# A change to a kernel

A Trainium2 kernel in Tile. Each change is traced through the code before it is run; then its result is given, and at the end why.

## The inputs

From the reference program:

~~~python
D_MODEL = 1024
BATCH = 1
SEQ = 256
DEPTH = 2
DIFF_QK_DIM = 64
DIFF_V_DIM = 2 * DIFF_QK_DIM
N_DIFF_HEADS = (D_MODEL // 2) // DIFF_V_DIM
DIFF_WIDTH = N_DIFF_HEADS * DIFF_V_DIM
SG_GROUP_DIM = 128
N_SG_GROUPS = (D_MODEL // 2) // SG_GROUP_DIM
SG_WIDTH = N_SG_GROUPS * SG_GROUP_DIM
MIX_WIDTH = DIFF_WIDTH + SG_WIDTH
CHUNK = 128
QK_COLS = N_DIFF_HEADS * 2 * DIFF_QK_DIM
IN_COLS = 2 * QK_COLS + DIFF_WIDTH + 2 * SG_WIDTH
ROPE_THETA = 10000.0
Q_BLOCK = 128
N_EXPERT_GROUPS = 4
EXPERTS_PER_GROUP = 8
N_EXPERTS = N_EXPERT_GROUPS * EXPERTS_PER_GROUP
TOP_K_IN_GROUP = 2
D_EXPERT = 512
DEEPNORM_ALPHA = (2.0 * DEPTH) ** 0.25
DEEPNORM_BETA = (8.0 * DEPTH) ** -0.25
LN_EPS = 1e-5
ADA_SCALE = 0.1
kernel_name = "hymba_diffattn_sgmlp_hmoe_deepnorm"
~~~

The reference program's inputs, by name, type and shape:

~~~text
x: float32 [1, 256, 1024]
c: float32 [1, 1024]
w_ada: float32 [2, 1024, 6144]
b_ada: float32 [2, 6144]
w_in: float32 [2, 1024, 2560]
lambda_q1: float32 [2, 64]
lambda_k1: float32 [2, 64]
lambda_q2: float32 [2, 64]
lambda_k2: float32 [2, 64]
subln_g: float32 [2, 128]
sg_ln_g: float32 [2, 4, 128]
sg_ln_b: float32 [2, 4, 128]
w_spatial: float32 [2, 4, 128, 128]
b_spatial: float32 [2, 4, 128]
w_out: float32 [2, 1024, 1024]
ln1_g: float32 [2, 1024]
ln1_b: float32 [2, 1024]
w_group: float32 [2, 1024, 4]
b_group: float32 [2, 4]
w_router: float32 [2, 4, 1024, 8]
b_router: float32 [2, 4, 8]
w_gate: float32 [2, 32, 1024, 512]
w_up: float32 [2, 32, 1024, 512]
w_down: float32 [2, 32, 512, 1024]
ln2_g: float32 [2, 1024]
ln2_b: float32 [2, 1024]
~~~

## The kernel

This version passes the check below. Parts that the changes do not touch are left out, as marked.

~~~python
import math
from contextlib import ExitStack
import concourse.bass as bass
import concourse.tile as tile
from concourse import mybir
from concourse._compat import with_exitstack
F32 = mybir.dt.float32
BF16 = mybir.dt.bfloat16
I32 = mybir.dt.int32
AF = mybir.ActivationFunctionType
ALU = mybir.AluOpType
AX = mybir.AxisListType
PSUM = bass.MemoryType.PSUM
P = 128
SLOTS = 64
RING = 17
UNCOND = 4
EPS = 1e-5
LNEXP = "natural_log_exp_and_others"
OFF = 1024.0
@with_exitstack
def kernel_body(
    ctx: ExitStack,
    tc: tile.TileContext,
    x, c, w_ada, b_ada, w_in, lambda_q1, lambda_k1, lambda_q2, lambda_k2, subln_g,
    sg_ln_g, sg_ln_b, w_spatial, b_spatial, w_out, ln1_g, ln1_b, w_group, b_group,
    w_router, b_router, w_gate, w_up, w_down, ln2_g, ln2_b, rope_cos, rope_sin,
    out,
):
    nc = tc.nc
    V, S, G, T = nc.vector, nc.scalar, nc.gpsimd, nc.tensor
    L = w_in.shape[0]
    D = x.shape[2]
    NT = x.shape[1]
    NTC = NT // P
    KD = D // P
    DE = w_gate.shape[3]
    KF = DE // P
    NE = w_gate.shape[1]
    NG = w_group.shape[2]
    EG = NE // NG
    NQ = NE // 4
    H = 4
    ALPHA = (2.0 * L) ** 0.25
    HALF = D // 2
    ctx.enter_context(tc.manual_schedule())
    ring = ctx.enter_context(tc.tile_pool(name="ring", bufs=1))
    const = ctx.enter_context(tc.tile_pool(name="const", bufs=1))
    small = ctx.enter_context(tc.tile_pool(name="small", bufs=2))
    rows = ctx.enter_context(tc.tile_pool(name="rows", bufs=1))
    pa = ctx.enter_context(tc.tile_pool(name="pa", bufs=2, space=PSUM))
    py = ctx.enter_context(tc.tile_pool(name="py", bufs=4, space=PSUM))
    pm = ctx.enter_context(tc.tile_pool(name="pm", bufs=2, space=PSUM))
    stream = []
    def add(key, src):
        stream.append((key, src))
    def add_k(keys_srcs):
        for hf in range(2):
            for key, w in keys_srcs:
                add(key + (hf,), w.rearrange("(p k) f -> p k f", k=KD)[:, 4 * hf:4 * hf + 4, :])
    def add_ada(l, qs):
        add_k([(("ada", l, q), w_ada[l][:, q * 512:(q + 1) * 512]) for q in qs])
    def add_in(l, secs):
        for s in secs:
            add_k([(("in", l, s), w_in[l][:, s * 512:(s + 1) * 512])])
    def add_out(l):
        for hf in (1, 0):
            for h in range(2):
                add(("out", l, h, hf), w_out[l][hf * 512:(hf + 1) * 512, h * 512:(h + 1) * 512]
                    .rearrange("(k p) f -> p k f", p=P))
    def add_experts(l):
        for e in range(0, NE, 2):
            for nm, w in (("gate", w_gate), ("up", w_up)):
                add_k([((nm, l, e + j), w[l, e + j]) for j in (0, 1)])
            for h in range(2):
                for j in (0, 1):
                    add(("down", l, e + j, h), w_down[l, e + j][:, h * 512:(h + 1) * 512]
                        .rearrange("(k p) f -> p k f", p=P))
    Q_, K_, V_, U_, VS_ = 0, 1, 2, 3, 4
    for l in range(L):
        if l == 0:
            for q in range(4):
                add_ada(0, [q])
            add_in(l, [Q_])
        if l > 0:
            add_ada(l, [4, 5])
            add_in(l, [Q_])
        add_in(l, [K_, VS_, U_, V_])
        if l + 1 < L:
            add_ada(l, [4, 5])
            add_ada(l + 1, [0, 1, 2, 3])
        add_out(l)
        add_ada(l, [6, 7, 8, 9])
        add_ada(l, [10, 11])
        add_experts(l)
    slots = [ring.tile([P, 4 * 512], F32, tag=f"w{i}", name=f"w{i}") for i in range(RING)]
    held = {}
    counts = {}
    done_keys = set()
    pos = {"issued": 0, "done": 0}
    def pump(limit=RING):
        while pos["issued"] < len(stream) and pos["issued"] - pos["done"] < limit:
            key, src = stream[pos["issued"]]
            v = slots[pos["issued"] % RING].rearrange("p (k f) -> p k f", k=4)
            e = key[2] if key[0] in ("gate", "up", "down") else -1
            if e >= UNCOND and len(key) == 4:
                n = nc.values_load(counts[key[1]][0:1, e:e + 1], engines=[mybir.EngineType.SP],
                                   min_val=0, max_val=NT)
                nc.sync.dma_start(v, src, cond=n > 0)
            else:
                nc.sync.dma_start(v, src)
            held[key] = v
            pos["issued"] += 1
    def done(*keys):
        done_keys.update(keys)
        while pos["done"] < len(stream) and stream[pos["done"]][0] in done_keys:
            held.pop(stream[pos["done"]][0])
            pos["done"] += 1
        pump()
    class Work:
        def __init__(self, name, sizes):
            self.stack, self.sizes, self.name = ExitStack(), sizes, name
            self.pool = self.stack.enter_context(tc.tile_pool(name=name, bufs=1))
        def tile(self, shape, dt, tag, name, bufs=None):
            return self.pool.tile(shape, dt, tag=tag, name=f"{name}_{self.name}", bufs=bufs or self.sizes.get(tag, 1))
    def front_pool(l):
        return Work(f"front{l}", {"t2": 3, "aT": 2})
    def moe_pool(l):
        return Work(f"moe{l}", {"XT": 3})
    cT = const.tile([P, KD], F32, name="cT")
    nc.sync.dma_start(cT, c.rearrange("o (p k) -> (o p) k", k=KD))
    X = const.tile([P, NTC, KD, P], F32, name="X")
    fp = front_pool(0)
    xin = fp.tile([P, NTC, D], F32, tag="hT", name="xin")
    def Xn(tci, half=None):
        v = X[:, tci] if half is None else X[:, tci, :, half * 64:(half + 1) * 64]
        return v.rearrange("t k p -> t p k")
    badac = const.tile([P, L, 6, KD], F32, name="badac")
    nc.sync.dma_start(badac, b_ada.rearrange("l (s p k) -> p l s k", s=6, k=KD))
    cos = const.tile([P, NTC, 32], F32, name="cos")
    nc.sync.dma_start(cos, rope_cos.rearrange("(c p) f -> p c f", p=P))
    sin = const.tile([P, NTC, 32], F32, name="sin")
    nc.sync.dma_start(sin, rope_sin.rearrange("(c p) f -> p c f", p=P))
    pump(6)
    for tci in range(NTC):
        nc.sync.dma_start(xin[:, tci, :], x[0, tci * P:(tci + 1) * P, :])
    ident = const.tile([P, P], F32, name="ident")
    G.memset(ident, 0.0)
    G.affine_select(ident, ident, pattern=[[-1, P]], base=0, channel_multiplier=1,
                    compare_op=ALU.not_equal, fill=1.0)
    identb = const.tile([P, P], BF16, name="identb")
    V.tensor_copy(identb, ident)
    maskb = const.tile([P, P], BF16, name="maskb")
    G.memset(maskb, 0.0)
    G.affine_select(maskb, maskb, pattern=[[-1, P]], base=0, channel_multiplier=1,
                    compare_op=ALU.is_ge, fill=-3.0e37)
    onesb = const.tile([P, P], BF16, name="onesb")
    G.memset(onesb, 1.0)
    upper = const.tile([P, P], BF16, name="upper")
    G.memset(upper, 1.0)
    G.affine_select(upper, upper, pattern=[[1, P]], base=0, channel_multiplier=-1,
                    compare_op=ALU.is_gt, fill=0.0)
    iota = const.tile([P, SLOTS], F32, name="iota")
    G.iota(iota, pattern=[[1, SLOTS]], base=-int(OFF), channel_multiplier=0,
           allow_small_or_imprecise_dtypes=True)
    desc = const.tile([P, 8], F32, name="desc")
    G.iota(desc, pattern=[[-1, 8]], base=8, channel_multiplier=0, allow_small_or_imprecise_dtypes=True)
    onec = const.tile([P, 1], F32, name="onec")
    G.memset(onec, 1.0)
    dma = nc.sync.dma_start
    lncol = const.tile([P, 4, L, KD], F32, name="lncol")
    assert L == 2
    R_LN1G, R_LN1B, R_LN2G, R_LN2B, R_ADA, R_SG, R_BS, R_RT, NROW = 0, 2, 4, 6, 8, 12, 14, 15, 16
    rw3 = const.tile([P, D], BF16, name="rw3")
    pick3 = const.tile([P, 32], BF16, name="pick3")
    pick = const.tile([P, 32], F32, name="pick")
    V.tensor_tensor(pick, ident[:, 0:32], ident[:, 64:96], op=ALU.add)
    V.tensor_tensor(pick3, pick, ident[:, 96:128], op=ALU.add)
    rws = const.tile([NROW, 1], F32, name="rws")
    G.memset(rws, ALPHA)
    for r in (R_LN2G + L - 1, R_LN2B + L - 1):
        G.affine_select(rws, rws, pattern=[[0, 1]], base=-r, channel_multiplier=1,
                        compare_op=ALU.not_equal, fill=1.0)
    G.affine_select(rws, rws, pattern=[[0, 1]], base=R_ADA - 1, channel_multiplier=-1,
                    compare_op=ALU.is_ge, fill=1.0)
    fold = const.tile([P, NG + NE], F32, name="fold")
    V.tensor_tensor(fold, ident[:, 0:NG + NE], ident[:, 64:64 + NG + NE], op=ALU.add)
    sublnc = const.tile([P, L], F32, name="sublnc")
    selg = const.tile([P, 2], F32, name="selg")
    for i in range(2):
        V.tensor_tensor(selg[:, i:i + 1], ident[:, 64 * i:64 * i + 1], ident[:, 64 * i + 32:64 * i + 33], op=ALU.add)
    wrs = [const.tile([P, KD, NG + NE], F32, name=f"wr{l}") for l in range(L)]
    lam = const.tile([P, L], F32, name="lam")
    stage = {}
    def lam_init(l):
        return 0.8 - 0.6 * math.exp(-0.3 * l)
    def load_spatial(l, fp):
        wsp = fp.tile([P, 4, P], F32, tag="t2", name=f"wsp{l}")
        (dma if l == 0 else G.dma_start)(wsp, w_spatial[l].rearrange("g t s -> t g s"))
        stage["w", l] = wsp
    def spatial_T(l, fp):
        wsp = stage.pop(("w", l))
        G.affine_select(wsp, wsp, pattern=[[0, 4], [-1, P]], base=0, channel_multiplier=1,
                        compare_op=ALU.is_ge, fill=0.0)
        ps = pm.tile([P, 4, P], F32, tag="m", name=f"wTps{l}")
        for g in range(4):
            T.transpose(ps[:, g, :], wsp[:, g, :], ident)
        wT = fp.tile([P, 4, P], F32, tag="wT", name=f"wT{l}")
        V.tensor_copy(wT, ps)
        return wT
    def setup_loads(fp):
        rw = fp.tile([NROW, D], F32, tag="zu", name="rw")
        stage["rw"] = rw
        V.memset(rw, 0.0)
        dma(rw[R_LN1G:R_LN1G + L], ln1_g)
        dma(rw[R_LN1B:R_LN1B + L], ln1_b)
        dma(rw[R_LN2G:R_LN2G + L], ln2_g)
        dma(rw[R_LN2B:R_LN2B + L], ln2_b)
        dma(rw[R_ADA:R_ADA + 2 * L], b_ada.rearrange("l (h s d) -> (l h) s d", h=2, s=3)[:, 2, :])
        dma(rw[R_SG:R_SG + L, 0:512], sg_ln_g.rearrange("l g f -> l (g f)"))
        dma(rw[R_SG:R_SG + L, 512:1024], sg_ln_b.rearrange("l g f -> l (g f)"))
        dma(rw[R_BS:R_BS + 1], b_spatial.rearrange("(o l) g t -> o (l g t)", o=1))
        dma(sublnc, subln_g.rearrange("l (p o) -> p l o", o=1))
        rb = rw[R_RT:R_RT + 1, 0:L * (NG + NE)].rearrange("o (l n) -> o l n", l=L)
        dma(rb[:, :, 0:NG], b_group.rearrange("(o l) g -> o l g", o=1))
        dma(rb[:, :, NG:], b_router.rearrange("(o l) g e -> o l (g e)", o=1))
        gst = fp.tile([1, 2, 2, L * 64], F32, tag="gr", name="lamst")
        lst = [gst[:, i] for i in range(2)]
        for i, w in enumerate((lambda_q1, lambda_k1, lambda_q2, lambda_k2)):
            dma(lst[i // 2][:, i % 2, :], w.rearrange("(o l) f -> o (l f)", o=1))
        stage["lam"] = lst
        load_spatial(0, fp)
        for i, w in enumerate((ln1_g, ln1_b, ln2_g, ln2_b)):
            dma(lncol[:, i], w.rearrange("l (p k) -> p l k", k=KD))
        for l in range(L):
            st = fp.tile([P, 3 * P], F32, tag="aT", name=f"rst{l}")
            rg = st[:, 0:KD * NG].rearrange("p (k g) -> p k g", g=NG)
            dma(rg, w_group[l].rearrange("(p k) g -> p k g", k=KD))
            G.tensor_copy(wrs[l][:, :, 0:NG], rg)
            rr = st[:, P:P + KD * NE].rearrange("p (g k e) -> p g k e", g=NG, e=EG)
            dma(rr, w_router[l].rearrange("g (p k) e -> p g k e", k=KD))
            G.tensor_copy(wrs[l][:, :, NG:].rearrange("p k (g e) -> p g k e", g=NG), rr)
    def setup_compute():
        lst = stage.pop("lam")
        sm = const.tile([1, 2, L], F32, name="lamsm")
        for i in range(2):
            V.tensor_tensor(lst[i][:, 0, :], lst[i][:, 0, :], lst[i][:, 1, :], op=ALU.mult)
            V.tensor_reduce(sm[:, i, :], lst[i][:, 0, :].rearrange("o (l f) -> o l f", l=L), axis=AX.X, op=ALU.add)
        ex = const.tile([1, 2, L], F32, name="lamex")
        S.activation(ex, sm, AF.Exp)
        lr = const.tile([1, L], F32, name="lamrow")
        V.tensor_tensor(lr, ex[:, 1, :], ex[:, 0, :], op=ALU.subtract)
        for l in range(L):
            V.tensor_scalar_add(lr[:, l:l + 1], lr[:, l:l + 1], -lam_init(l))
        ps = pm.tile([P, 512], F32, tag="m", name="lamps")
        T.matmul(ps[:, 0:L], onec[0:1, :].to_broadcast([1, P]), lr, start=True, stop=True)
        V.tensor_copy(lam, ps[:, 0:L])
    def split_rows(fp):
        rw = stage.pop("rw")
        V.tensor_scalar_mul(rw, rw, rws)
        four = fp.tile([NROW, 4, 32], F32, tag="t2", name="four")
        V.tensor_copy(four, ident[0:NROW, 0:32].unsqueeze(1).to_broadcast([NROW, 4, 32]))
        for c0 in (0, 512):
            sl = slice(c0, c0 + 512)
            ps = pm.tile([P, 512], F32, tag="m", name="rwps")
            T.matmul(ps, four.rearrange("r a b -> r (a b)"), rw[:, sl],
                     start=True, stop=True)
            V.tensor_copy(rw3[:, sl], ps)
            r1 = fp.tile([P, 512], F32, tag="t2", name="rwr")
            V.tensor_tensor(r1, ps, rw3[:, sl], op=ALU.subtract)
            V.tensor_copy(rw3[64:P, sl], r1[64:P])
            V.tensor_tensor(r1[96:P], r1[96:P], rw3[96:P, sl], op=ALU.subtract)
            V.tensor_copy(rw3[96:P, sl], r1[96:P])
    def spread(ps, r, c0, n, start, stop):
        T.matmul(ps, pick3[:, r:r + 1].to_broadcast([P, ps.shape[0]]), rw3[:, c0:c0 + n], start=start, stop=stop)
    csl = const.tile([P, KD], F32, name="csl")
    S.activation(csl, cT, AF.Silu)
    def cs(k):
        return csl[:, k:k + 1].to_broadcast([P, 32])
    S.preload_act_table_set(LNEXP)
    modc = const.tile([P, L, 4, KD], F32, name="modc")
    def ada_add(l, first, raw):
        src = 0 if first == 0 else 3
        V.tensor_tensor(modc[:, l, first:first + 2, :], raw, badac[:, l, src:src + 2, :], op=ALU.add)
    def ada_cols(l, first, base, pool):
        ps = pa.tile([P, 512], F32, tag="a", name=f"ada{l}_{base}")
        for k in range(KD):
            for j in range(4):
                T.matmul(ps[32 * j:32 * j + 32], cs(k), held["ada", l, base + j, k // 4][:, k % 4, :],
                         start=(k == 0), stop=(k == KD - 1))
            if k % 4 == 3:
                done(*[("ada", l, base + j, k // 4) for j in range(4)])
        r = pool.tile([P, 512], F32, tag="t2", name=f"adar{l}_{first}")
        S.copy(r, ps)
        raw = small.tile([P, 2, KD], F32, tag="adaraw", name=f"adaraw{l}_{first}")
        for k0 in (0, 4):
            tp = pm.tile([64, 4, 2, 2, 32], F32, tag="m", name="adaT")
            for k in range(4):
                T.transpose(tp[:, k].rearrange("p w h c -> p (w h c)"), r[:, k0 + k::KD], ident)
            for h in range(2):
                V.tensor_copy(raw[64 * h:64 * h + 64, :, k0:k0 + 4].rearrange("p w k -> p k w"),
                              tp[:, :, :, h, 0])
        ada_add(l, first, raw)
    def ada_cols_first(l, first, base, pool, x_in):
        raw = small.tile([P, 2, KD], F32, tag="adaraw", name=f"adaraw{l}_{first}")
        for q in range(4):
            ps = pa.tile([P, 512], F32, tag="a", name=f"ada{l}_{base}_{q}")
            for hf in range(2):
                w = held["ada", l, base + q, hf]
# ... lines 310 to 313 left out
            r = pool.tile([P, 512], F32, tag="t2", name=f"adar{l}_{first}_{q}")
# ... lines 315 to 318 left out
            for k0 in (0, 4):
                tp = pm.tile([64, 4, 4, 32], F32, tag="m", name="adaT")
# ... lines 321 to 324 left out
    def gate_sum(l, base, which):
        ps = pa.tile([P, 512], F32, tag="a", name=f"gate{l}_{base}")
        for i in range(2):
            spread(ps[64 * i:64 * i + 32], R_ADA + 2 * l + which // 3, i * 512, 512, True, False)
        for k in range(0, KD, 2):
# ... lines 330 to 335 left out
            if k % 4 == 2:
                done(*[("ada", l, base + i, k // 4) for i in range(2)])
        return ps
    def gate_copy(l, which, ps, pool, tag="t2"):
        r = pool.tile([P, 512], F32, tag=tag, name=f"gr{l}_{which}")
        S.copy(r, ps)
        return r
    def gate_finish(full, r):
        for h in range(2):
            ps2 = pm.tile([P, 512], F32, tag="m", name="gtps")
            T.matmul(ps2, selg[:, h:h + 1].to_broadcast([P, P]), r, start=True, stop=True)
            S.activation(full[:, h * 512:(h + 1) * 512], ps2, AF.Identity, bias=onec)
    def rescale_step(h, r, op):
        ps = pm.tile([P, 512], F32, tag="m", name="rsps")
        spread(ps, r, h * 512, 512, True, True)
        for tci in range(NTC):
            V.tensor_tensor(Xn(tci, h), Xn(tci, h), ps.rearrange("t (p k) -> t p k", k=KD), op=op)
    def rescale(rg, rb):
        for h in range(2):
            rescale_step(h, rg, ALU.mult)
            rescale_step(h, rb, ALU.add)
    def affine_cols(l, sub):
        gc = small.tile([P, KD], F32, tag=f"gc{sub}", name=f"gc{l}_{sub}")
        bc = small.tile([P, KD], F32, tag=f"bc{sub}", name=f"bc{l}_{sub}")
        sh, sc = modc[:, l, 2 * sub, :], modc[:, l, 2 * sub + 1, :]
        V.tensor_scalar_add(gc, sc, 1.0)
        if sub == 0 and l == 0:
            V.tensor_copy(bc, sh)
            return gc, bc
        g, b = (lncol[:, 0, l], lncol[:, 1, l]) if sub else (lncol[:, 2, l - 1], lncol[:, 3, l - 1])
        V.tensor_tensor(bc, b, gc, op=ALU.mult)
        V.tensor_tensor(bc, bc, sh, op=ALU.add)
        V.tensor_tensor(gc, gc, g, op=ALU.mult)
        return gc, bc
    def rstd_of(dst, v, scale, shape, nm, meanwhile=None):
        ve = small.tile(shape, F32, tag="rs_v" + nm, name="rsv")
        V.tensor_scalar(ve, v, scale, EPS, op0=ALU.mult, op1=ALU.add)
        y = small.tile(shape, F32, tag="rs_y" + nm, name="rsy")
# ... lines 374 to 377 left out
        t = small.tile(shape, F32, tag="rs_t" + nm, name="rst")
        if shape[1] == 1:
            V.scalar_tensor_tensor(t, y, ve, y, op0=ALU.mult, op1=ALU.mult)
        else:
            V.tensor_tensor(t, y, y, op=ALU.mult)
            V.tensor_tensor(t, t, ve, op=ALU.mult)
        V.tensor_scalar(t, t, -0.5, 1.5, op0=ALU.mult, op1=ALU.add)
        V.tensor_tensor(dst, y, t, op=ALU.mult)
    def mean_rstd(st):
        mv = small.tile([P, 2], F32, tag="mv", name="mv")
        V.bn_aggr(mv, st)
        rs = small.tile([P, 1], F32, tag="rs", name="rs")
        rstd_of(rs, mv[:, 1:2], 1.0, [P, 1], "ln")
        return mv[:, 0:1], rs
    def normalise(tci):
        st = small.tile([P, 2, 6], F32, tag="bnst", name="bnst")
        flat = X[:, tci].rearrange("t k p -> t (k p)")
        for h in range(2):
            V.bn_stats(st[:, h, :], flat[:, h * 512:(h + 1) * 512])
        mu, rs = mean_rstd(st)
        V.tensor_scalar(flat, flat, mu, rs, op0=ALU.subtract, op1=ALU.mult)
    def normalise_psum(tci, ps, st):
        V.bn_stats(st[:, 1, :], ps[1])
        mu, rs = mean_rstd(st)
        nm = small.tile([P, 1], F32, tag="nm", name="nm")
        V.scalar_tensor_tensor(nm, mu, -1.0, rs, op0=ALU.mult, op1=ALU.mult)
        S.activation(Xn(tci, 1), ps[1].rearrange("t (p k) -> t p k", k=KD), AF.Identity, scale=rs, bias=nm)
        V.tensor_scalar(Xn(tci, 0), ps[0].rearrange("t (p k) -> t p k", k=KD), mu, rs,
                        op0=ALU.subtract, op1=ALU.mult)
    def make_hT(dst_k, gc, bc, tci):
        for kk in range(0, KD, 4):
            ps = pm.tile([P, 4, P], F32, tag="m", name="hTps")
            for k in range(4):
                T.transpose(ps[:, k, :], X[:, tci, kk + k, :], ident)
            for i in range(4):
                k = kk + i
                dst = dst_k(k)[:, tci * P:(tci + 1) * P]
                if kk == 0:
                    V.tensor_scalar(dst, ps[:, i, :], gc[:, k:k + 1], bc[:, k:k + 1], op0=ALU.mult, op1=ALU.add)
                else:
                    S.activation(dst, ps[:, i, :], AF.Identity, scale=gc[:, k:k + 1], bias=bc[:, k:k + 1])
    def mixing(l, fp, y_prev, sts):
        hT = fp.tile([P, KD, NT], F32, tag="hT", name="hT")
        def section(l, s, tci):
            ps = pa.tile([P, 512], F32, tag="a", name=f"sec{l}_{s}_{tci}")
            for k in range(KD):
                T.matmul(ps, hT[:, k, tci * P:(tci + 1) * P], held["in", l, s, k // 4][:, k % 4, :],
                         start=(k == 0), stop=(k == KD - 1))
                if tci == NTC - 1 and k % 4 == 3:
                    done(("in", l, s, k // 4))
            return ps
        gc, bc = affine_cols(l, 0)
        if l > 0:
# ... lines 431 to 441 left out
        qk = fp.tile([P, 2, H, NT], F32, tag="qk", name="qk")
        rq = {}
        def rope(ps, which, tci):
            pv = ps.rearrange("t (m h f) -> t m h f", h=2, f=32)
            a = fp.tile([P, 8, 2, 32], F32, tag="t2", name="ropea")
            b = fp.tile([P, 8, 2, 32], F32, tag="t2", name="ropeb")
# ... lines 448 to 456 left out
        def qk_T(which, tci):
            a = rq.pop((which, tci))
            ps = pm.tile([P, H, P], F32, tag="m", name="qkTps")
            for h in range(H):
                T.transpose(ps[:, h, :], a[:, h * P:(h + 1) * P], ident)
            S.copy(qk[:, which, :, tci * P:(tci + 1) * P], ps)
        zv = fp.tile([P, NTC, 512], F32, tag="zv", name="zv")
        def vs_part(tci):
            ps = section(l, VS_, tci)
            S.activation(zv[:, tci, :], ps, AF.Gelu)
        def vs_stats():
            mv = small.tile([P, NTC, 4, 2], F32, tag="sgmv", name="sgmv")
            for tci in range(NTC):
                for g in range(4):
                    st = small.tile([P, 6], F32, tag="sgst", name="sgst")
                    V.bn_stats(st, zv[:, tci, g * P:(g + 1) * P])
                    V.bn_aggr(mv[:, tci, g, :], st)
            rs = small.tile([P, NTC, 4], F32, tag="sgrs", name="sgrs")
            rstd_of(rs.rearrange("p c g -> p (c g)"), mv[:, :, :, 1].rearrange("p c g -> p (c g)"), 1.0,
                    [P, NTC * 4], "sg")
            return mv, rs
        def vs_norm(mv, rs):
            for tci in range(NTC):
                for g in range(4):
                    z = zv[:, tci, g * P:(g + 1) * P]
                    V.tensor_scalar(z, z, mv[:, tci, g, 0:1], rs[:, tci, g:g + 1], op0=ALU.subtract, op1=ALU.mult)
            for c0, op in ((0, ALU.mult), (512, ALU.add)):
                ps = pm.tile([P, 512], F32, tag="m", name="sgps")
                spread(ps, R_SG + l, c0, 512, True, True)
                for tci in range(NTC):
                    V.tensor_tensor(zv[:, tci, :], zv[:, tci, :], ps, op=op)
        kcols = [(0, P), (P, 3 * P)]
        es = {}
        def scores(h):
            s_ps = [py.tile([P, 512], F32, tag="s", name=f"s{h}_{m}") for m in range(2)]
# ... lines 492 to 499 left out
            mx = small.tile([P, 2, 2], F32, tag="mx", name="mx")
            e = fp.tile([P, 2, 3 * P], F32, tag="t2", name=f"e{h}")
            sm = small.tile([P, 2, 2], F32, tag="smx", name="smx")
# ... lines 503 to 521 left out
        def a_T(h):
            e = es.pop(h)
            ps = pm.tile([P, 3, P], F32, tag="m", name="aTps")
            for i in range(3):
                T.transpose(ps[:, i, :], e[:, 0, i * P:(i + 1) * P], ident)
            t = fp.tile([P, 3, P], F32, tag="aT", name=f"aT{h}")
            V.tensor_copy(t, ps)
            aTs[h] = t
        def att(h):
            vh = slice(h * P, (h + 1) * P)
            t = aTs.pop(h)
            T.matmul(ovs[0][:, h, :], t[:, 0, :], vv[:, 0, vh], start=True, stop=True)
            T.matmul(ovs[1][:, h, :], t[:, 1, :], vv[:, 0, vh], start=True, stop=False)
            T.matmul(ovs[1][:, h, :], t[:, 2, :], vv[:, 1, vh], start=False, stop=True)
        def att_norm(ov, qc):
            ss = small.tile([P, H], F32, tag="attss", name="attss")
            at = fp.tile([P, H, P], F32, tag="t2", name=f"at{qc}")
            for h in range(H):
                S.activation(at[:, h, :], ov[:, h, :], AF.Square, accum_out=ss[:, h:h + 1])
            rs = small.tile([P, H], F32, tag="attrs", name="attrs")
            rstd_of(rs, ss, 1.0 / P, [P, H], "at")
            V.tensor_tensor(at, ov, rs.unsqueeze(2).to_broadcast([P, H, P]), op=ALU.mult)
            return at
        def att_T(qc, at):
            ps = pm.tile([P, H, P], F32, tag="m", name="attT")
            for h in range(H):
                T.transpose(ps[:, h, :], at[:, h, :], ident)
            V.tensor_scalar(cat[:, :, qc * P:(qc + 1) * P], ps, sublnc[:, l:l + 1], 1.0 - lam_init(l),
                            op0=ALU.mult, op1=ALU.mult)
        def spatial(wT):
            for n in range(NTC):
                ps = py.tile([P, 512], F32, tag="s", name="mix")
                spread(ps, R_BS, l * 512, 512, True, True)
                for g in range(4):
                    T.matmul(ps[:, g * P:(g + 1) * P], zv[:, n, g * P:(g + 1) * P], wT[:, g, :],
                             start=False, stop=True, skip_group_check=True)
                zn = zu[:, :, n * P:(n + 1) * P]
                V.tensor_tensor(zn, zn, ps.rearrange("c (g t) -> c g t", g=4), op=ALU.mult)
        def u_part(g):
            ps = pa.tile([P, 512], F32, tag="a", name=f"u{g}")
            for k in range(KD):
                T.matmul(ps[:, 0:NT], held["in", l, U_, k // 4][:, k % 4, g * P:(g + 1) * P], hT[:, k, :],
                         start=(k == 0), stop=(k == KD - 1))
                if g == 3 and k % 4 == 3:
                    done(("in", l, U_, k // 4))
            S.activation(zu[:, g, :], ps[:, 0:NT], AF.Gelu)
# ... lines 568 to 573 left out
        zu = fp.tile([P, 4, NT], F32, tag="zu", name="zu")
# ... lines 575 to 586 left out
        if l > 0:
            for h in range(2):
                for r, op in ((R_LN2G, ALU.mult), (R_LN2B, ALU.add)):
                    ps = pm.tile([P, 512], F32, tag="m", name="rsps")
                    spread(ps, r + l - 1, h * 512, 512, True, True)
                    row = fp.tile([P, 512], F32, tag="t2", name="rsrow")
# ... lines 593 to 605 left out
        vv = fp.tile([P, NTC, 512], F32, tag="zv", name="vv")
# ... lines 607 to 612 left out
        ovs = [py.tile([P, 512], F32, tag="s", name=f"att{qc}").rearrange("t (h d) -> t h d", h=H) for qc in range(NTC)]
        cg = fp.tile([P, 2, D], F32, tag="hT", name="cg")
# ... lines 615 to 627 left out
        def wo(tci, h, hf):
            w = held["out", l, h, hf]
            if hf == 1:
                o_ps[tci].append(py.tile([P, 512], F32, tag="s", name=f"wo{tci}{h}"))
            for kk in range(4):
                T.matmul(o_ps[tci][h], (cat, zu)[hf][:, kk, tci * P:(tci + 1) * P], w[:, kk, :],
                         start=(hf == 1 and kk == 0), stop=(hf == 0 and kk == 3))
            if tci == NTC - 1:
                done(("out", l, h, hf))
# ... lines 637 to 648 left out
    def residual(tci, h, ps, gt, pool):
        t = pool.tile([P, 512], F32, tag="t2", name="res")
        V.tensor_tensor(t, ps, gt[:, h * 512:(h + 1) * 512], op=ALU.mult)
        xv = Xn(tci, h)
        V.tensor_tensor(xv, xv, t.rearrange("t (p k) -> t p k", k=KD), op=ALU.add)
    def one_hot_max(lg, n, nm):
        shape = [P, NTC, n]
        m = small.tile([P, NTC, 1], F32, tag="ohm" + nm, name="ohm" + nm)
        V.tensor_reduce(m, lg, axis=AX.X, op=ALU.max)
        oh = small.tile(shape, F32, tag="oh" + nm, name="oh" + nm)
        V.tensor_tensor(oh, lg, m.to_broadcast(shape), op=ALU.is_equal)
        V.tensor_tensor(oh, oh, desc[:, 0:n].unsqueeze(1).to_broadcast(shape), op=ALU.mult)
        f = small.tile([P, NTC, 1], F32, tag="ohf" + nm, name="ohf" + nm)
        V.tensor_reduce(f, oh, axis=AX.X, op=ALU.max)
        V.tensor_tensor(oh, oh, f.to_broadcast(shape), op=ALU.is_equal)
        return m, oh
    def routing(l, wr, fp):
        Xp = fp.tile([P, KD, 3 * NTC * P // 2], F32, tag="Xp", name="Xp")
        parts = Xp.bitcast(BF16).rearrange("t k (a c d) -> t a c k d", a=3, c=NTC)
        rem = []
        for tci in range(NTC):
            S.copy(parts[:, 0, tci], X[:, tci])
            rem.append(fp.tile([P, KD, P], F32, tag=("eo", "XT")[tci], name=f"rem{tci}"))
# ... lines 672 to 674 left out
        hTs = [fp.tile([P, KD // 2, NT], F32, tag="XT", name=f"hT{i}") for i in range(2)]
        def hk(k):
            return hTs[k // 4][:, k % 4]
        for tci in range(NTC):
            S.copy(parts[:, 1, tci], rem[tci])
# ... lines 680 to 682 left out
        NL = NG + NE
        lgT = fp.tile([P, NT], F32, tag="sg", name="lgT")
        G.memset(lgT, 0.0)
        ps = pa.tile([P, 512], F32, tag="a", name="rt")
# ... lines 687 to 692 left out
        ps2 = pa.tile([P, 512], F32, tag="a", name="rt2")
# ... lines 694 to 697 left out
        lg = small.tile([P, NTC, NL], F32, tag="lg", name="lg", bufs=1)
        V.tensor_copy(lg, lgp)
        gsum = gate_sum(l, 10, 5)
        gl = lg[:, :, 0:NG]
        gm, goh = one_hot_max(gl, NG, "g")
        gbs = [goh[:, tci, :].unsqueeze(2).to_broadcast([P, NG, EG]) for tci in range(NTC)]
        sh4 = [P, NTC, NG, EG]
        big = small.tile(sh4, F32, tag="big", name="big", bufs=1)
        for tci in range(NTC):
            V.tensor_tensor(big[:, tci], lg[:, tci, NG:].rearrange("p (g e) -> p g e", g=NG), gbs[tci], op=ALU.mult)
        sel = small.tile([P, NTC, EG], F32, tag="sel", name="sel")
        V.tensor_reduce(sel, big.rearrange("p c g e -> p c e g"), axis=AX.X, op=ALU.add)
# ... lines 710 to 712 left out
        both = small.tile([P, NTC, EG], F32, tag="both", name="both")
        V.tensor_tensor(both, o1, o2, op=ALU.add)
        mk = small.tile(sh4, BF16, tag="mk", name="mk")
        for tci in range(NTC):
            V.tensor_tensor(mk[:, tci], gbs[tci], both[:, tci, :].unsqueeze(1).to_broadcast([P, NG, EG]), op=ALU.mult)
        mkf = mk.rearrange("p c g e -> p c (g e)")
        ps3 = pa.tile([P, 512], F32, tag="a", name="rt3")
# ... lines 720 to 726 left out
        ge = small.tile([P, NTC, NG], F32, tag="ge", name="ge")
        V.tensor_tensor(ge, gl, gm.to_broadcast([P, NTC, NG]), op=ALU.subtract)
        S.activation(ge, ge, AF.Exp)
        d = small.tile([P, NTC, 1], F32, tag="dd", name="dd")
        V.tensor_tensor(d, m2, m1, op=ALU.subtract)
        S.activation(d, d, AF.Exp)
        posm = small.tile([P, NTC, NE], F32, tag="posm", name="posm")
        V.scalar_tensor_tensor(posm, mkf, -OFF, pos_ps, op0=ALU.mult, op1=ALU.add)
        def rest(pool):
            gp = small.tile([P, NTC, 1], F32, tag="gp", name="gp")
            V.tensor_reduce(gp, ge, axis=AX.X, op=ALU.add)
            V.reciprocal(gp, gp)
            w1 = small.tile([P, NTC, 1], F32, tag="w1", name="w1")
# ... lines 740 to 742 left out
            w2 = small.tile([P, NTC, 1], F32, tag="w2", name="w2")
# ... lines 744 to 747 left out
            comb = small.tile(sh4, F32, tag="comb", name="comb")
            for tci in range(NTC):
                V.tensor_tensor(comb[:, tci], gbs[tci], o1[:, tci, :].unsqueeze(1).to_broadcast([P, NG, EG]), op=ALU.mult)
            combf = comb.rearrange("p c g e -> p c (g e)")
            counts[l] = small.tile([1, NE], I32, tag="cn", name="cn")
            V.tensor_copy(counts[l], cnt_ps[0:1, :])
            ovc = small.tile([P, NTC, NE], F32, tag="ovc", name="ovc")
            V.tensor_scalar(ovc, pos_ps, float(SLOTS), None, op0=ALU.is_ge)
            V.tensor_tensor(ovc, ovc, combf, op=ALU.mult)
            cm = small.tile([P, 1], F32, tag="cm", name="cm")
            V.tensor_reduce(cm, cnt_ps, axis=AX.X, op=ALU.max)
            ci = small.tile([P, 1], I32, tag="ci", name="ci")
            V.tensor_copy(ci, cm)
            return combf, ovc, ci
        hTs.clear()
        return gc, bc, Xp, posm, rest, gsum
    def experts(l, gc, bc, Xp, posm, rest, gsum, mp):
        Gs, Ws, XTs = {}, {}, {}
        parts = Xp.bitcast(BF16).rearrange("t k (a c d) -> t a c k d", a=3, c=NTC)
        def selection(q):
            g = mp.tile([P, NTC, 4 * SLOTS], BF16, tag="G", name=f"G{q}")
            for tci in range(NTC):
                sh = [P, 4, SLOTS]
                V.tensor_tensor(g[:, tci, :].rearrange("p (e s) -> p e s", s=SLOTS), iota.unsqueeze(1).to_broadcast(sh),
                                posm[:, tci, 4 * q:4 * q + 4].unsqueeze(2).to_broadcast(sh), op=ALU.is_equal)
            Gs[q] = g
        def weights(q):
            w = mp.tile([P, NTC, 4 * SLOTS], F32, tag="W", name=f"W{q}")
            for tci in range(NTC):
                sh = [P, 4, SLOTS]
                V.tensor_tensor(w[:, tci, :].rearrange("p (e s) -> p e s", s=SLOTS),
                                Gs[q][:, tci, :].rearrange("p (e s) -> p e s", s=SLOTS),
                                comb[:, tci, 4 * q:4 * q + 4].unsqueeze(2).to_broadcast(sh), op=ALU.mult)
            Ws[q] = w
        def gather(q):
            g = Gs[q]
            for j in range(2):
                XTs[2 * q + j] = mp.tile([P, KD, P], F32, tag="XT", name=f"XT{2 * q + j}", bufs=3)
            for kk in range(0, KD, 2):
                ps = pm.tile([P, 2, 2, P], F32, tag="m", name="gps")
# ... lines 788 to 792 left out
                for k in (kk, kk + 1):
                    for j in range(2):
                        dst = XTs[2 * q + j][:, k, :]
                        if kk % 4 == 0:
                            V.tensor_scalar(dst, ps[:, k - kk, j, :], gc[:, k:k + 1], bc[:, k:k + 1],
                                            op0=ALU.mult, op1=ALU.add)
                        else:
                            S.activation(dst, ps[:, k - kk, j, :], AF.Identity,
                                         scale=gc[:, k:k + 1], bias=bc[:, k:k + 1])
        y = [[py.tile([P, 512], F32, tag="s", name=f"y{tci}{h}") for h in range(2)] for tci in range(NTC)]
        wts, eos = {}, {}
        def proj(i, nm):
            xt = XTs[i]
            ps = pa.tile([P, 512], F32, tag="a", name=f"{nm}{i}")
            for k in range(KD):
                for j in range(2):
                    T.matmul(ps[64 * j:64 * j + 64], xt[:, k, 64 * j:64 * j + 64],
                             held[nm, l, 2 * i + j, k // 4][:, k % 4, :], start=(k == 0), stop=(k == KD - 1))
                if k % 4 == 3:
                    done(*[(nm, l, 2 * i + j, k // 4) for j in range(2)])
            return ps
        def scatter(i, tci, hs=(0, 1)):
            wt, eo = wts[i], eos[i]
            for h in hs:
                T.matmul(y[tci][h], wt[:, tci, :], eo[:, h, :],
                         start=(i == 0), stop=(i == NE // 2 - 1))
        def add_x():
            for tci in range(NTC):
                for h in range(2):
                    T.matmul(y[tci][h], ident, Xn(tci, h), start=False, stop=False)
        def w_T(i):
            w = Ws[i // 2]
            ps = pm.tile([P, NTC, P], F32, tag="m", name="wtps")
            for tci in range(NTC):
                T.transpose(ps[:, tci, :], w[:, tci, (i % 2) * P:(i % 2 + 1) * P], ident)
            t = mp.tile([P, NTC, P], F32, tag="wt", name=f"wt{i}", bufs=1)
            S.copy(t, ps)
            wts[i] = t
# ... lines 831 to 834 left out
        gt2 = rows.tile([P, D], F32, tag="row", name=f"gt{l}")
        weights(0)
        for i in range(NE // 2):
            gps = proj(i, "gate")
            sg = mp.tile([P, 512], F32, tag="sg", name=f"sg{i}", bufs=1)
# ... lines 840 to 846 left out
            a = mp.tile([P, 512], F32, tag="a", name=f"act{i}", bufs=1)
# ... lines 848 to 852 left out
            ps = pm.tile([P, KF, P], F32, tag="m", name="atps")
            for kk in range(KF):
                T.transpose(ps[:, kk, :], a[:, kk * P:(kk + 1) * P], ident)
            aT = mp.tile([P, KF, P], F32, tag="aT", name=f"eaT{i}", bufs=1)
# ... lines 857 to 864 left out
            eo = mp.tile([P, 2, 512], F32, tag="eo", name=f"eo{i}", bufs=1)
            eos[i] = eo
            for h in range(2):
                ps = pm.tile([P, 512], F32, tag="m", name="dps")
# ... lines 869 to 873 left out
                V.tensor_tensor(eo[:, h, :], ps, gt2[:, h * 512:(h + 1) * 512], op=ALU.mult)
                done(*[("down", l, 2 * i + j, h) for j in range(2)])
            if i == NE // 2 - 3:
                rescale(R_LN1G + l, R_LN1B + l)
            if i == NE // 2 - 2:
                add_x()
        S.preload_act_table_set(LNEXP)
        st = small.tile([P, NTC, 2, 6], F32, tag="bnst2", name="bnst2")
        for tci in range(NTC):
            scatter(NE // 2 - 1, tci, (0,))
        for tci in range(NTC):
            scatter(NE // 2 - 1, tci, (1,))
        for tci in range(NTC):
            V.bn_stats(st[:, tci, 0, :], y[tci][0])
        sts = [st[:, tci] for tci in range(NTC)]
        return y, sts, ovc, ci, gt2
    def spill(l, gc, bc, Xp, ovc, ci, gt, y, sts, mp):
        n = nc.values_load(ci[0:1, 0:1], min_val=0, max_val=NT)
        with tc.If(n > SLOTS):
            for tci in range(NTC):
                for h in range(2):
                    V.tensor_copy(Xn(tci, h), y[tci][h].rearrange("t (p k) -> t p k", k=KD))
            parts = Xp.bitcast(BF16).rearrange("t k (a c d) -> t a c k d", a=3, c=NTC)
            for k in range(KD):
                ps = pa.tile([P, 512], F32, tag="a", name="ovh")
                for tci in range(NTC):
                    for a in range(3):
                        T.matmul(ps[:, tci * P:(tci + 1) * P], parts[:, a, tci, k, :], identb,
                                 start=(a == 0), stop=(a == 2))
                S.activation(Xp[:, k, 0:NT], ps[:, 0:NT], AF.Identity, scale=gc[:, k:k + 1], bias=bc[:, k:k + 1])
            with tc.For_i(0, NE, 1) as e:
                for kk in range(KF):
                    f0 = kk * P
                    wg = mp.tile([P, KD, P], F32, tag="XT", name="ovg", bufs=3)
                    G.dma_start(wg, w_gate[l][bass.ds(e, 1), :, f0:f0 + P].rearrange(
                        "o (p k) f -> p (o k) f", k=KD))
                    wu = mp.tile([P, KD, P], F32, tag="XT", name="ovu", bufs=3)
                    G.dma_start(wu, w_up[l][bass.ds(e, 1), :, f0:f0 + P].rearrange(
                        "o (p k) f -> p (o k) f", k=KD))
                    wd = mp.tile([P, D], F32, tag="eo", name="ovd", bufs=1)
                    G.dma_start(wd, w_down[l][bass.ds(e, 1), f0:f0 + P, :].rearrange("o p f -> p (o f)"))
                    gps = pa.tile([P, 512], F32, tag="a", name="ovgp")
                    ups = pa.tile([P, 512], F32, tag="a", name="ovup")
                    for ps, w in ((gps, wg), (ups, wu)):
                        for k in range(KD):
                            T.matmul(ps[:, 0:NT], w[:, k, :], Xp[:, k, 0:NT], start=(k == 0), stop=(k == KD - 1))
                    aT = mp.tile([P, NT], F32, tag="sg", name="ova", bufs=1)
                    S.activation(aT, gps[:, 0:NT], AF.Silu)
                    V.tensor_tensor(aT, aT, ups[:, 0:NT], op=ALU.mult)
                    for tci in range(NTC):
                        for h in range(2):
                            T.matmul(y[tci][h], aT[:, tci * P:(tci + 1) * P], wd[:, h * 512:(h + 1) * 512],
                                     start=(kk == 0), stop=(kk == KF - 1))
                for tci in range(NTC):
                    for h in range(2):
                        t = mp.tile([P, 512], F32, tag="t2", name="ovt")
                        V.tensor_scalar_mul(t, y[tci][h], ovc[:, tci, bass.ds(e, 1)])
                        V.tensor_tensor(t, t, gt[:, h * 512:(h + 1) * 512], op=ALU.mult)
                        xv = Xn(tci, h)
                        V.tensor_tensor(xv, xv, t.rearrange("t (p k) -> t p k", k=KD), op=ALU.add)
            for tci in range(NTC):
                for h in range(2):
                    T.matmul(y[tci][h], ident, Xn(tci, h), start=True, stop=True)
                V.bn_stats(sts[tci][:, 0, :], y[tci][0])
    y, sts = None, None
    for l in range(L):
        if l == 0:
            setup_loads(fp)
            pump()
            def x_in():
                for tci in range(NTC):
                    (V.tensor_copy if tci else S.copy)(X[:, tci], xin[:, tci].rearrange("t (p k) -> t k p", k=KD))
            ada_cols_first(0, 0, 0, fp, x_in)
            del xin
        else:
            fp = front_pool(l)
            load_spatial(l, fp)
        mixing(l, fp, y, sts)
        fp.stack.close()
        mp = moe_pool(l)
        gc, bc, Xp, posm, rest, gsum = routing(l, wrs[l], mp)
        y, sts, ovc, ci, gt2 = experts(l, gc, bc, Xp, posm, rest, gsum, mp)
        spill(l, gc, bc, Xp, ovc, ci, gt2, y, sts, mp)
        S.preload_act_table_set(LNEXP)
        if l + 1 == L:
            fg = mp.tile([P, D], F32, tag="XT", name="fing", bufs=3)
            fb = []
            for h in range(2):
                ps = pa.tile([P, 512], F32, tag="a", name="fingps")
                spread(ps, R_LN2G + l, h * 512, 512, True, True)
                S.copy(fg[:, h * 512:(h + 1) * 512], ps)
            for h in range(2):
                fb.append(pm.tile([P, 512], F32, tag="m", name="finbps"))
                spread(fb[h], R_LN2B + l, h * 512, 512, True, True)
            mv = small.tile([P, NTC, 2], F32, tag="fmv", name="fmv")
            for tci in range(NTC):
                V.bn_stats(sts[tci][:, 1, :], y[tci][1])
            for tci in range(NTC):
                V.bn_aggr(mv[:, tci, :], sts[tci])
            rs = small.tile([P, NTC], F32, tag="frs", name="frs")
            os = [mp.tile([P, D], F32, tag="XT", name=f"o{tci}", bufs=3) for tci in range(NTC)]
            pieces = [(tci, h, slice(h * 512, (h + 1) * 512)) for tci in range(NTC) for h in range(2)]
            def centre():
                for tci, h, cs in pieces:
                    V.scalar_tensor_tensor(os[tci][:, cs], y[tci][h], mv[:, tci, 0:1], fg[:, cs],
                                           op0=ALU.subtract, op1=ALU.mult)
            rstd_of(rs, mv[:, :, 1], 1.0, [P, NTC], "fin", centre)
            for tci, h, cs in pieces:
                o = os[tci][:, cs]
                V.scalar_tensor_tensor(o, o, rs[:, tci:tci + 1], fb[h], op0=ALU.mult, op1=ALU.add)
                (nc.sync if h else S).dma_start(out[0, tci * P:(tci + 1) * P, cs], o)
        mp.stack.close()
_INS = ['x', 'c', 'w_ada', 'b_ada', 'w_in', 'lambda_q1', 'lambda_k1', 'lambda_q2', 'lambda_k2', 'subln_g',
        'sg_ln_g', 'sg_ln_b', 'w_spatial', 'b_spatial', 'w_out', 'ln1_g', 'ln1_b', 'w_group', 'b_group',
        'w_router', 'b_router', 'w_gate', 'w_up', 'w_down', 'ln2_g', 'ln2_b']
_OUTS = [((1, 256, 1024), 'float32')]
def _rope_tables(seq, dim):
    import numpy as _np
    inv = 1.0 / (_np.float32(10000.0) ** (_np.arange(0, dim, 2, dtype=_np.float32) / _np.float32(dim)))
    ang = _np.arange(seq, dtype=_np.float32)[:, None] * inv[None, :].astype(_np.float32)
    return _np.cos(ang).astype(_np.float32), _np.sin(ang).astype(_np.float32)
def kernel(**inputs):
    import numpy as _np
    import concourse.bacc as _bacc
    import concourse.tile as _tile
    from concourse import mybir as _mybir
    from concourse.bass_utils import run_bass_kernel_spmd as _run
    nc = _bacc.Bacc("TRN2", target_bir_lowering=False, num_devices=1)
    arrays, args = {}, []
    def take(name, a):
        arrays[f"in_{name}_dram"] = a
        args.append(nc.dram_tensor(f"in_{name}_dram", a.shape, _mybir.dt.from_np(a.dtype),
                                   kind="ExternalInput").ap())
    for name in _INS:
        take(name, _np.ascontiguousarray(inputs[name]))
    cos, sin = _rope_tables(256, 64)
    take("rope_cos", cos)
    take("rope_sin", sin)
    for i, (shape, dtype) in enumerate(_OUTS):
        args.append(nc.dram_tensor(f"out_{i}_dram", shape, _mybir.dt.from_np(_np.dtype(dtype)),
# ... lines 1014 to 1016 left out
    r = _run(nc, [arrays], core_ids=[0])
    return r.results[0]["out_0_dram"]
~~~

## The check

Each version is built for the chip and then run in the instruction-level simulator with its race detector on. The run must end, and the outputs must be finite and agree with the reference within bounds. A version can fail by a data race, a semaphore race, a deadlock, NaN or inf, wrong values, a read of memory that it has not written, or a refusal by the build. The simulator fills memory that was never written with NaN and refuses most reads of bytes that still belong to an earlier tile. Tile gives a tile its slot at its first write; tiles of one tag take their slots in the order in which the code first writes them, while other ready work may be reordered; a deadlock over slots is found when the kernel is built. The race detector takes semaphore waits and drains, with what follows from them, as order. Queue order serves between TensorE's matmuls and transposes, except in the row-tile case below; on another engine it does not order a compute instruction's write after an earlier compute instruction's read, whatever the distance. It also counts as data races, when nothing orders them, two engines on one PSUM bank and 32-partition quadrant, reads included; two matmuls from different row tiles of one tiling mode into one bank and quadrant; and two Pool instructions in which different Q7 cores both read or both write the same 16 partitions, the cores being counted from each operand's start partition. A wait on an engine's compute instruction covers its earlier compute instructions. Most reads of SBUF or PSUM bytes last written under another tensor's name are refused, padding included.

## Change 1, to the kernel above

~~~diff
--- before.py
+++ after.py
@@ -98,6 +98,7 @@
     counts = {}
     done_keys = set()
     pos = {"issued": 0, "done": 0}
+    later = []
     def pump(limit=RING):
         while pos["issued"] < len(stream) and pos["issued"] - pos["done"] < limit:
             key, src = stream[pos["issued"]]
@@ -111,6 +112,9 @@
                 nc.sync.dma_start(v, src)
             held[key] = v
             pos["issued"] += 1
+            for d, s_ in later[:2]:
+                nc.sync.dma_start(d, s_)
+            del later[:2]
     def done(*keys):
         done_keys.update(keys)
         while pos["done"] < len(stream) and stream[pos["done"]][0] in done_keys:
@@ -167,7 +171,8 @@
     G.iota(desc, pattern=[[-1, 8]], base=8, channel_multiplier=0, allow_small_or_imprecise_dtypes=True)
     onec = const.tile([P, 1], F32, name="onec")
     G.memset(onec, 1.0)
-    dma = nc.sync.dma_start
+    def dma(dst, src):
+        later.append((dst, src))
     lncol = const.tile([P, 4, L, KD], F32, name="lncol")
     assert L == 2
     R_LN1G, R_LN1B, R_LN2G, R_LN2B, R_ADA, R_SG, R_BS, R_RT, NROW = 0, 2, 4, 6, 8, 12, 14, 15, 16
@@ -196,7 +201,10 @@
         return 0.8 - 0.6 * math.exp(-0.3 * l)
     def load_spatial(l, fp):
         wsp = fp.tile([P, 4, P], F32, tag="t2", name=f"wsp{l}")
-        (dma if l == 0 else G.dma_start)(wsp, w_spatial[l].rearrange("g t s -> t g s"))
+        if l == 0:
+            dma(wsp, w_spatial[l].rearrange("g t s -> t g s"))
+        else:
+            G.dma_start(wsp, w_spatial[l].rearrange("g t s -> t g s"))
         stage["w", l] = wsp
     def spatial_T(l, fp):
         wsp = stage.pop(("w", l))
@@ -232,14 +240,18 @@
         load_spatial(0, fp)
         for i, w in enumerate((ln1_g, ln1_b, ln2_g, ln2_b)):
             dma(lncol[:, i], w.rearrange("l (p k) -> p l k", k=KD))
+        copies = []
+        def reorder(l, rg, rr):
+            G.tensor_copy(wrs[l][:, :, 0:NG], rg)
+            G.tensor_copy(wrs[l][:, :, NG:].rearrange("p k (g e) -> p g k e", g=NG), rr)
         for l in range(L):
             st = fp.tile([P, 3 * P], F32, tag="aT", name=f"rst{l}")
             rg = st[:, 0:KD * NG].rearrange("p (k g) -> p k g", g=NG)
             dma(rg, w_group[l].rearrange("(p k) g -> p k g", k=KD))
-            G.tensor_copy(wrs[l][:, :, 0:NG], rg)
             rr = st[:, P:P + KD * NE].rearrange("p (g k e) -> p g k e", g=NG, e=EG)
             dma(rr, w_router[l].rearrange("g (p k) e -> p g k e", k=KD))
-            G.tensor_copy(wrs[l][:, :, NG:].rearrange("p k (g e) -> p g k e", g=NG), rr)
+            copies.append(lambda l=l, rg=rg, rr=rr: reorder(l, rg, rr))
+        return copies
     def setup_compute():
         lst = stage.pop("lam")
         sm = const.tile([1, 2, L], F32, name="lamsm")
@@ -938,8 +950,10 @@
     y, sts = None, None
     for l in range(L):
         if l == 0:
-            setup_loads(fp)
+            copies = setup_loads(fp)
             pump()
+            for f in copies:
+                f()
             def x_in():
                 for tci in range(NTC):
                     (V.tensor_copy if tci else S.copy)(X[:, tci], xin[:, tci].rearrange("t (p k) -> t k p", k=KD))
~~~

### Trace

1. The diff, in order.
- `later = []` is added beside `pos`.
- `pump` gains `for d, s_ in later[:2]: nc.sync.dma_start(d, s_)` and `del later[:2]`, inside the `while`, after each ring load.
- `dma` changes from `nc.sync.dma_start` to a function that only appends `(dst, src)`.
- `load_spatial` picks `dma` for l = 0 and `G.dma_start` otherwise, into a "t2" tile.
- `setup_loads` no longer emits the two `G.tensor_copy` per layer (from the "aT" tiles `rst0` and `rst1` into `wrs[l]`). It returns closures that call `reorder`.
- The main loop calls `setup_loads(fp)`, then `pump()`, then each closure.

2. Name scope. `pump` is defined after `later`, in the same function, and `del later[:2]` mutates without rebinding, so no local is created. `dma(dst, src)` is called with two positional arguments everywhere in `setup_loads`. The lambdas bind `l=l, rg=rg, rr=rr`, so late binding does not merge the two layers. Nothing fails here.

3. First drain. `pump(6)` runs before `dma` is defined. `issued` goes from 0 to 6 while `issued - done < 6`; `later` is empty on each of the six trips, so nothing is drained. The `const` loads (`badac`, `cos`, `sin`, `xin`, `cT`) call `nc.sync.dma_start` directly and are untouched. State afterwards: issued = 6, done = 0, `later` empty.

4. Count of what `setup_loads` queues, in append order:
- 1 to 4: `ln1_g`, `ln1_b`, `ln2_g`, `ln2_b` rows of `rw`.
- 5: the `R_ADA` rows.
- 6, 7: the two `R_SG` halves.
- 8: `R_BS`.
- 9: `sublnc`.
- 10, 11: the two `rb` pieces.
- 12 to 15: the four lambda vectors, from `for i, w in enumerate((lambda_q1, lambda_k1, lambda_q2, lambda_k2))`.
- 16: `load_spatial(0, fp)`.
- 17 to 20: four `lncol[:, i]`.
- 21, 22: `rst0`, `w_group[0]` then `w_router[0]`.
- 23, 24: `rst1`, `w_group[1]` then `w_router[1]`.
The total is 24.

5. Does the `pump()` that follows drain all 24? The condition is `issued - done < 17`, with issued = 6 and done = 0. The stream is far longer than 17 (the ada and in sections of layer 0 alone exceed that), so the ring limit decides. Trips run at issued = 6, 7, ..., 16, which is 11 trips. First trip: ring load 6, then entries 1 and 2. Second trip: entries 3 and 4. Middle trip, the sixth (issued = 11): entries 11 and 12. Tenth trip: entries 19 and 20. Eleventh trip (issued = 16): entries 21 and 22, after which issued = 17 and the loop ends. Drained: 22. Left in `later`: entries 23 and 24.

6. Could some `done` call lie between `setup_loads` and the closures and add trips? The main loop reads `copies = setup_loads(fp)`, `pump()`, `for f in copies: f()`. No `done` stands between. The next `done` can only come with the consumers of the ada weights in `ada_cols_first`, called after the closures. The two entries are therefore still undelivered when the closures run.

7. Closure for l = 0. `reorder(0, ...)` reads `rg = st[:, 0:32]` and `rr` = columns 128 to 383 of `rst0`. Entries 21 and 22 have been emitted by the eleventh trip, and Tile tracks the read after write, placing the waits on the DMA semaphores. `wrs[0]` receives its data.

8. Closure for l = 1. `G.tensor_copy(wrs[1][:, :, 0:NG], rg)` reads columns 0 to 31 of `rst1`. Who wrote `rst1` under that name? `fp.tile(...)` only names it; the only writers are entries 23 and 24, still in the list. No memset covers it either: `V.memset(rw, 0.0)` covers `rw` alone. So in traced order the copy precedes every write of its source. Dependencies follow the order in which the code emits instructions, so the later DMA would be a write after this read and could not supply the value.

9. Can the other "aT" tile stand in for those bytes? `sizes` gives "aT" two slots, `rst0` being the first tile written there; nothing earlier under that tag in the front pool is printed, so the second slot has not been filled. Even if it held older bytes, they would belong to another name. The simulator would refuse the read of unwritten memory. Were the copy let through, `wrs[1]` would feed routing of layer 1 with NaN, later than the read itself.

10. The remaining deferred loads, briefly. `V.memset(rw, 0.0)` is emitted before the row DMAs, and entries 1 to 11 follow in the first six trips; `split_rows` is not called before the closures. The lambda tiles (12 to 15) are filled by the eighth trip, ahead of `setup_compute`. `wsp0` (16) gets its "t2" slot in the eighth trip, before the "adar" tiles that `ada_cols_first` takes from that tag, so the slot order keeps the code's order. `lncol` is complete after the tenth trip. Each of these closes on the count of step 5.

11. Ring side. The added SP DMAs go to other destinations than the ring slots; each ring load still writes `slots[issued % 17]` once, slots 6 to 16 here. The two leftover DMAs would go out at the first later `pump` that issues a load, too late for step 8. The body of `ada_cols_first` is partly left out, but it runs after the closures and cannot alter this.

12. Weighing. One fault is certain on every schedule: 24 entries against 22 drained, so both Pool copies of layer 1 read `rst1` before any instruction writes it. The alternatives are a builder objection to a tile with no first write, or NaN further on; both are later or less likely labels for the same read. The forecast is a refused read of memory that was never written.

Verdict before the run: it reads memory that it has not written, or goes out of bounds (chance of passing: 3 in 100).

### Result

The version read memory that it had not written, or went out of bounds.

~~~text
RuntimeError: Attempt to read data for sbuf tensor rst1_front0_174 (id: 54) accessed memory that's uninitialized
~~~

## Trying a fix

Steps 5 and 8 found this fault: 11 trips drain 22 of 24 queued loads, so `rst1_front0_174` in the message is the `rst1` whose two loads stay in `later`. A repair can emit that remainder between `pump()` and the closures, whatever the count.

~~~diff
--- before.py
+++ after.py
@@ -953,4 +953,7 @@
             copies = setup_loads(fp)
             pump()
+            for d, s_ in later:
+                nc.sync.dma_start(d, s_)
+            later.clear()
             for f in copies:
                 f()
~~~

The loop emits entries 23 and 24 after ring load 16 and before either `reorder`, so both halves of `rst1` that the copies read have a writer first. The pacing of two loads per ring load stays. No tile is added, and the first writes under "aT" and "t2" keep their order. The remaining risk is a fault in later code that the refused read hid; the unchanged consumers make that unlikely. Chance of passing: 93 in 100.

The patched version passed the check.

The patched version passed, which confirms that the missing writes of `rst1` were the fault; it was not run on a chip. The patch cures it: the flush after `pump()` empties `later` before the closures, for any number of entries. What it gives up is the spacing of the last two loads, which now follow entries 21 and 22 with no ring load in between. The try's sentence that the pacing stays therefore holds only for the first 22 entries. Draining more entries per ring load inside `pump` is another place to mend.

## Why change 1 failed

The deciding rule is in the message (a read needs an earlier write) and in the code's emission order: Tile tracks dependencies from the accesses traced so far, so a load emitted later cannot feed an earlier read. Before the change, `dma` was `nc.sync.dma_start` itself, so each load stood ahead of its copy.

From the code, a chip would copy whatever bytes lay in that slot into `wrs[1]`; that was not run.

The trace in hindsight. Steps 4, 5 and 8 decided it, and they hold: recounted, the list of queued entries, the trips from issued = 6 to 16 and the two drained per trip agree with the code, and so do the column ranges in step 7.

Step 3 counts `xin` among the `const` loads, but `xin` is a tile of the front pool; nothing turned on it, since its load also calls `nc.sync.dma_start` directly.

Step 9 left open whether other bytes might lie in the second "aT" slot; the message settles that the tile read as uninitialized. Steps 6 and 11 mention `ada_cols_first`, partly left out, but nothing rested on its missing lines because it runs after the closures. Step 12's alternatives, a builder objection or a later NaN, did not come first. The check found no second fault in the patched version.

To carry over. When loads are moved into a list that a bounded loop drains a few at a time, count, for each reader, the trips the loop makes before that reader is emitted times the batch, and see that this reaches the entries it reads. The entries at the tail of the list are the ones most easily left behind.
